# A change to a kernel

A Trainium2 kernel in Tile. Each change is traced through the code before it is run; then its result is given, and at the end why.

## The inputs

From the reference program:

~~~python
D_MODEL = 1024
BATCH = 1
SEQ = 2048
DEPTH = 1
GRID_W = 64
CTX_LEN = 256
D_MIX = D_MODEL
RET_DIM = 64
RET_WIDTH = D_MIX // 2
RET_HEADS = RET_WIDTH // RET_DIM
RWKV_DIM = 64
RWKV_WIDTH = D_MIX - RET_WIDTH
RWKV_HEADS = RWKV_WIDTH // RWKV_DIM
DECAY_LORA = 64
ICLR_LORA = 64
GATE_LORA = 128
CHUNK = 128
CONV_W = 3
N_EXPERTS = 16
EC_CAPACITY = 2
D_EXPERT = D_MODEL
ROPE_BASE = 10000.0
NORM_EPS = 1e-6
RWKV_GN_EPS = 64e-5
RET_COLS = 5 * RET_WIDTH
RWKV_SPLITS = (RWKV_WIDTH, RWKV_WIDTH, RWKV_WIDTH, DECAY_LORA, DECAY_LORA, ICLR_LORA, GATE_LORA, GATE_LORA)
RWKV_COLS = sum(RWKV_SPLITS)
D_IN = RET_COLS + RWKV_COLS
kernel_name = 'hybrid_retention_rwkv7_ecmoe_dit_layer'
_drawn_inputs = setup_inputs
def setup_inputs(seed: int = 0) -> dict:
    key = jax.random.key(seed)
    ks = jax.random.split(key, 24)
    nrm = lambda k, shape, s: s * jax.random.normal(k, shape, jnp.float32)
    L, D, W, E, F = DEPTH, D_MODEL, RWKV_WIDTH, N_EXPERTS, D_EXPERT
    return {
        'x': nrm(ks[0], (BATCH, SEQ, D), 1.0),
        'c': nrm(ks[1], (BATCH, D), 1.0),
        'ctx': nrm(ks[2], (BATCH, CTX_LEN, D), 1.0),
        'c_ctx': nrm(ks[3], (D,), 1.0),
        'w_mod': nrm(ks[4], (L, D, 6 * D), 0.5 * D ** -0.5),
        'b_mod': nrm(ks[5], (L, 6 * D), 0.02),
        'norm_gains': 1.0 + nrm(ks[6], (L, 4, D), 0.1),
        'w_in': nrm(ks[7], (L, D, D_IN), D ** -0.5),
        'rwkv_conv': jnp.array([0.3, 1.0, 0.3], jnp.float32)[None, :, None] + nrm(ks[8], (L, CONV_W, RWKV_COLS), 0.05),
        'rwkv_w0': jnp.linspace(-6.0, -1.0, W, dtype=jnp.float32) + nrm(ks[9], (L, 2, W), 0.1),
        'rwkv_w2': nrm(ks[10], (L, 2, DECAY_LORA, W), 0.5 * DECAY_LORA ** -0.5),
        'rwkv_a0': nrm(ks[11], (L, W), 0.1),
        'rwkv_a2': nrm(ks[12], (L, ICLR_LORA, W), 0.5 * ICLR_LORA ** -0.5),
        'rwkv_g2': nrm(ks[13], (L, 2, GATE_LORA, W), GATE_LORA ** -0.5),
        'rwkv_k_k': 0.85 + nrm(ks[14], (L, W), 0.05),
        'rwkv_k_a': 1.0 + nrm(ks[15], (L, W), 0.05),
        'rwkv_r_k': nrm(ks[16], (L, W), 0.1),
        'rwkv_lnx_w': 1.0 + nrm(ks[17], (L, W), 0.1),
        'rwkv_lnx_b': nrm(ks[18], (L, W), 0.02),
        'w_out': nrm(ks[19], (L, D_MIX, D), D_MIX ** -0.5),
        'w_router': nrm(ks[20], (L, D, E), D ** -0.5),
        'w_gate': nrm(ks[21], (L, E, D, F), D ** -0.5),
        'w_up': nrm(ks[22], (L, E, D, F), D ** -0.5),
        'w_down': nrm(ks[23], (L, E, F, D), F ** -0.5),
    }
def setup_inputs(seed=0):
    import zlib
    import numpy as np
    out = dict(_drawn_inputs(seed))
    spreads = {}
    factors = {'rwkv_lnx_b': 6.423}
    for name, (base, spread) in spreads.items():
        noise = np.random.default_rng([zlib.crc32(name.encode()), seed]).standard_normal(out[name].shape)
        drawn = base * np.exp(spread * noise) if base else spread * noise
        out[name] = __import__('jax').numpy.asarray(drawn.astype(out[name].dtype))
    for name, factor in factors.items():
        out[name] = (out[name] * factor).astype(out[name].dtype)
    return out
~~~

## The kernel

This version passes the check below. Parts that the changes do not touch are left out, as marked.

~~~python
from contextlib import ExitStack
import numpy as np
import concourse.bass as bass
import concourse.tile as tile
from concourse import mybir
from concourse._compat import with_exitstack
F32 = mybir.dt.float32
F32R = mybir.dt.float32r
BF16 = mybir.dt.bfloat16
I32 = mybir.dt.int32
AF = mybir.ActivationFunctionType
OP = mybir.AluOpType
AX = mybir.AxisListType
PSUM = bass.MemoryType.PSUM
D = 1024
T = 2048
TC = 256
HD = 64
W = 512
KT = 8
RET = 2560
# ... lines 22 to 25 left out
P_CONV, P_W0, P_A0, P_KK, P_KA, P_RK, P_G, P_B = 0, 48, 56, 60, 64, 68, 72, 80
P_N = 96
def constants():
    f = np.float32
    c = {}
    c["ident"] = np.eye(128, dtype=f)
    blk = np.zeros((128, 128), f)
    blk[:64, :64] = 1
    blk[64:, 64:] = 1
    c["blk"] = blk
    c["centre"] = (np.eye(128, dtype=f) - blk / f(64)).astype(f)
# ... lines 37 to 65 left out
class K:
    pass
@with_exitstack
def body(ctx: ExitStack, tc, a, out, scratch, stop=None, only=None):
    nc = tc.nc
    g = K()
    consts = ctx.enter_context(tc.tile_pool(name="consts", bufs=1))
    ident = consts.tile([128, 128], F32, name="ident")
    nc.sync.dma_start(out=ident, in_=a["c_ident"])
# ... lines 75 to 80 left out
    prm = consts.tile([128, P_N], F32, name="prm")
# ... lines 82 to 84 left out
    g.r, g.nkk, g.b, g.km = (scratch(n, [4, 128, NTOK]) for n in ("s_r", "s_nkk", "s_b", "s_km"))
    g.sf, g.sb = (scratch(n, [4, 128, NTOK]) for n in ("s_sf", "s_sb"))
    g.v = scratch("s_v", [NTOK, W])
    g.g = scratch("s_g", [2, T, W])
    g.bon = scratch("s_bon", [T, W])
    g.mod = scratch("s_mod", [4, D])
    g.kvf = scratch("s_kvf", [NTOK // 128, 128, 256])
    g.rb = scratch("s_rb", [T // 128, 128, 256])
    g.ret = scratch("s_ret", [NTOK, RET])
    g.hT = scratch("s_hT", [NTOK // 128, 128, 2, KT, 128], F32R)
# ... lines 95 to 100 stand in the diff
        with ExitStack() as es:
            u = K()
            big = es.enter_context(tc.tile_pool(name="ub", bufs=2))
            one = es.enter_context(tc.tile_pool(name="u1", bufs=1))
            u.wp = es.enter_context(tc.tile_pool(name="uw", bufs=2))
            u.blk = one.tile([128, 128], F32, name="blk")
            nc.sync.dma_start(out=u.blk, in_=a["c_blk"])
            u.centre = one.tile([128, 128], F32, name="centre")
            nc.sync.dma_start(out=u.centre, in_=a["c_centre"])
            u.pps = pps = es.enter_context(tc.tile_pool(name="up", bufs=1, space=PSUM))
            csk = one.tile([128, KT, 2], F32, name="csk")
# ... lines 112 to 119 left out
            craw = pool.tile([16, 128], F32, name="craw")
            nc.sync.dma_start(out=craw[0:8, :], in_=a["c"].rearrange("o (n c) -> (o n) c", c=128))
            nc.sync.dma_start(out=craw[8:16, :], in_=a["c_ctx"].rearrange("(n c) -> n c", c=128))
            wm = []
            for j in range(2):
                wm.append(pool.tile([128, KT, 256], F32, name="wm", bufs=2))
                nc.sync.dma_start(out=wm[j], in_=wv[:, :, 256 * j:256 * j + 256])
            raw = pool.tile([128, 128], F32, name="praw")
            nc.vector.memset(raw, 0.0)
            def rows(r0, src, n):
                nc.gpsimd.dma_start(out=raw[r0:r0 + n, :], in_=src.rearrange("o (n c) -> (o n) c", c=128))
            rows(P_G, gains[0:1, :], 8)
            rows(P_B, b_mod[:, 0:2048], 16)
            cv = a["rwkv_conv"].rearrange("l t n -> (l t) n")
            for t in range(3):
                rows(P_CONV + 16 * t, cv[t:t + 1, 0:1664], 13)
                nc.gpsimd.dma_start(out=raw[P_CONV + 16 * t + 13:P_CONV + 16 * t + 14, 0:64], in_=cv[t:t + 1, 1664:1728])
                rows(P_CONV + 16 * t + 14, cv[t:t + 1, 1728:1984], 2)
            w0 = a["rwkv_w0"].rearrange("l t n -> (l t) n")
            for t in range(2):
                rows(P_W0 + 4 * t, w0[t:t + 1, :], 4)
            for r0, name in ((P_A0, "rwkv_a0"), (P_KK, "rwkv_k_k"), (P_KA, "rwkv_k_a"), (P_RK, "rwkv_r_k")):
                rows(r0, a[name], 4)
            def normed(src, n, rows):
                xt = one.tile([128, D], F32, name="hx", bufs=3)
                for r0, ap in rows:
                    nc.sync.dma_start(out=xt[r0:r0 + ap.shape[0], :], in_=ap)
                junk = one.tile([128, D], BF16, name="hjunk")
                ss = one.tile([128, 1], F32, name="hss", bufs=4)
                nc.scalar.activation(junk[:n], xt[:n], AF.Square, accum_out=ss[:n])
                nc.scalar.activation(ss[:n], ss[:n], AF.Sqrt, scale=1.0 / D, bias=eps1[:n])
                nc.vector.reciprocal(ss[:n], ss[:n])
                nc.vector.tensor_scalar(xt[:n], xt[:n], ss[:n], None, op0=OP.mult)
                return xt
# ... lines 154 to 160 stand in the diff
                nc.scalar.activation(h[:, :m], src, AF.Identity, scale=s1[:, k, s:s + 1], bias=sh1[:, k, s:s + 1])
                nc.scalar.copy(out=hi, in_=h[:, :m])
                nc.vector.tensor_sub(lo, h[:, :m], hi.bitcast(F32))
            def steps(segs):
                c0 = 0
                for s, t0, n in merged(segs):
                    for o in range(0, n, 256):
                        yield s, t0 + o, min(256, n - o), c0 + 1 + o
                    c0 += n + 2
            def merged(segs):
                r = []
                for s, t0, n in segs:
                    if r and r[-1][0] == s and r[-1][1] + r[-1][2] == t0:
                        r[-1] = (s, r[-1][1], r[-1][2] + n)
                    else:
                        r.append((s, t0, n))
                return r
            def tiles_of(s, t0, m):
                src = ctx_d if s else x_d
                return [normed(src, 128, [(0, src[t0 + j:t0 + j + 128, :])]) for j in range(0, m, 128)]
            def new():
                return (big.tile([128, KT, WIDTH], F32R, name="hi"), big.tile([128, KT, WIDTH], F32R, name="lo"))
            def edges(segs, hi, lo):
                c0 = 0
                for s, t0, n in merged(segs):
                    for tok, col in ((t0 - 1, c0), (t0 + n, c0 + 1 + n)):
                        for i, dst in enumerate((hi, lo)):
                            if s or tok < 0 or tok >= T:
                                hv = zero
                            else:
                                hv = halo[:, :, i, HALOS[tok]:HALOS[tok] + 1].bitcast(F32)
                            nc.vector.tensor_copy(dst[:, :, col:col + 1], hv)
                    c0 += n + 2
            def store(s, t0, m, c, hi, lo):
                for j in range(0, m, 128):
# ... lines 196 to 214 stand in the diff
                                 pt[:, 0:16].rearrange("p (s k) -> p s k", s=2))
            hi, lo = new()
            wait = pool.tile([128, KT, 768], F32, name="wait")
            spot = lambda s, t0: 0 if s else 256 + t0
            for s, t0, m, c in steps(PARTS[0]):
                xs = tiles_of(s, t0, m)
                for k in range(KT):
                    o = spot(s, t0)
                    nc.vector.tensor_copy(wait[:, k, o:o + m], turned(xs, 128, k)[:, :m])
            hx = normed(x_d, 4, [(0, x_d[511:513, :]), (2, x_d[1279:1281, :])])
            pt = pps.tile([128, 512], F32, name="pz", bufs=2)
            for j in range(8):
                if j >= 2:
                    wm.append(pool.tile([128, KT, 256], F32, name="wm", bufs=2))
# ... lines 229 to 242 stand in the diff
            nc.vector.tensor_add(sh1, pv[:, 0:8], bb[:, 0:8, None].to_broadcast([128, 8, 2]))
            nc.vector.tensor_add(s1, pv[:, 8:16], bb[:, 8:16, None].to_broadcast([128, 8, 2]))
            nc.vector.tensor_scalar(s1, s1, 1.0, None, op0=OP.add)
            nc.vector.tensor_mul(s1, s1, prm[:, P_G:P_G + 8, None].to_broadcast([128, 8, 2]))
            nc.vector.tensor_scalar(u.nk_k, prm[:, P_KK:P_KK + 4], -1.0, None, op0=OP.mult)
            nc.vector.tensor_scalar(u.ka1, prm[:, P_KA:P_KA + 4], -1.0, 1.0, op0=OP.mult, op1=OP.add)
            for k in range(KT):
                modulated(turned([hx], 4, k)[:, :4], k, 0, halo[:, k, 0, :], halo[:, k, 1, :], 4)
            edges(PARTS[0], hi, lo)
            for s, t0, m, c in steps(PARTS[0]):
                for k in range(KT):
                    o = spot(s, t0)
                    modulated(wait[:, k, o:o + m], k, s, hi[:, k, c:c + m], lo[:, k, c:c + m], m)
            for s, t0, m, c in steps(PARTS[0]):
                store(s, t0, m, c, hi, lo)
            pp.close()
            u.tp = es.enter_context(tc.tile_pool(name="ut", bufs=1))
            u.csk = csk
# ... lines 261 to 266 stand in the diff
                    if j and len(merged(segs)) > 1:
# ... lines 268 to 278 stand in the diff
            cols = slice(2048 + 256 * j, 2048 + 256 * j + 256)
            acc = u.tp.tile([128, 256], F32, name="macc")
            for k in range(KT):
                if k % MK == 0:
                    wk = u.tp.tile([128, MK, 256], F32, name="mw", bufs=2)
                    nc.gpsimd.dma_start(out=wk, in_=w_mod.rearrange("(k p) n -> p k n", p=128)[:, k:k + MK, cols])
                w = wk[:, k % MK, :]
                if k == 0:
                    nc.vector.tensor_scalar(acc, w, u.csk[:, k, 0:1], None, op0=OP.mult)
                else:
# ... lines 289 to 301 stand in the diff
        ntok = sum(p[2] for p in pieces)
        offs = [sum(p[2] for p in pieces[:i]) for i in range(NP)]
        def weights(*cols):
            h = wp.tile([128, KT, 256], F32R, name="whi")
            l = wp.tile([128, KT, 256], F32R, name="wlo")
            n = sum(m for _, m in cols)
            for k in range(0, KT, 2):
                raw = wp.tile([128, 2, 256], F32, name="wraw", bufs=2)
                o = 0
                for c, m in cols:
                    nc.sync.dma_start(out=raw[:, :, o:o + m], in_=wv[:, k:k + 2, c:c + m])
                    o += m
                nc.scalar.copy(out=h[:, k:k + 2, :n], in_=raw[:, :, :n])
                nc.vector.tensor_sub(l[:, k:k + 2, :n], raw[:, :, :n], h[:, k:k + 2, :n].bitcast(F32))
            return h, l
        def col_of(s, t0):
            return T + t0 if s else t0
        base_p = tp
        def conv(w, wc, m, pi, prow, dst):
            h, l = w
            s, t0, n, c0 = pieces[pi]
            for o in range(0, n, 256):
                ps = pps.tile([128, 258], F32, name="pu", bufs=3)
# ... lines 325 to 331 stand in the diff
                t1 = base_p.tile([128, 256], F32, name="cv1", bufs=2)
                nc.scalar.activation(t1[:m], ps[:m, 1:257], AF.Copy, scale=w_[1])
# ... lines 334 to 339 stand in the diff
        lw = tp.tile([128, 2, W], F32, name="lw")
        w2 = a["rwkv_w2"].rearrange("l t r n -> (l t r) n")
        nc.sync.dma_start(out=lw[:, 0, :], in_=w2)
# ... lines 343 to 439 stand in the diff
        nc.vector.reciprocal(rn[:, :n], rn[:, :n])
# ... lines 441 to 447 stand in the diff
        nc.vector.tensor_scalar(t[:, :n], ic, prm[:, P_KA + hp:P_KA + hp + 1], u.ka1[:, hp:hp + 1],
                                op0=OP.mult, op1=OP.add)
        nc.gpsimd.tensor_mul(km, t[:, :n], k)
        nc.sync.dma_start(out=g.km[hp, :, c:c + n], in_=km)
    if not only:
        columns_phase()
    if stop == "u":
        return
# ... lines 456 to 464 stand in the diff
        def __init__(self, engine):
            self.engine = engine
        def __getattr__(self, name):
            return in_order(getattr(self.engine, name))
    vec, act, pool = Ordered(nc.vector), Ordered(nc.scalar), Ordered(nc.gpsimd)
    def rwkv():
        with ExitStack() as es:
            one = es.enter_context(tc.tile_pool(name="s1", bufs=1))
            pps = es.enter_context(tc.tile_pool(name="sp", bufs=1, space=PSUM))
# ... lines 474 to 476 left out
            offs = [sc[:, 256:320], sc[:, 320:384]]
# ... lines 478 to 489 left out
            H = [slice(0, 64), slice(64, 128)]
            hc = lambda h: slice(64 * h, 64 * h + 64)
            v16 = lambda x: x.rearrange("p (n t) -> p n t", t=C)
            END = object()
            ended = []
            def fill(n):
                for i in range(n):
                    step = next(columns, END)
                    if step is END:
                        ended.append(True)
# ... lines 500 to 503 left out
            class Job:
                def __init__(self, d, col, rows, store, is_ctx, last):
                    self.d, self.col, self.rows, self.store, self.ctx, self.last = d, col, rows, store, is_ctx, last
# ... lines 507 to 519 left out
                def loads_b(self):
                    col = self.col
                    self.bk = one.tile([128, 8, 4, C], F32, name="bk")
                    for z in range(2):
                        for src, o in ((g.b, 3 * z), (g.km, 1 + z)):
                            for m in range(2):
                                t0 = col + 128 * m + 64 * z
                                nc.sync.dma_start(out=self.bk[:, m:8:2, o, :],
                                                  in_=src[:, :, t0:t0 + C].rearrange("h p t -> p h t"))
                def decays(self):
                    d, rev, cum, ar = self.d, self.rev, self.cum, self.ar
                    e_all, e_before, e_end = ((slice(0, 64), slice(1, 65), 0) if d else
                                              (slice(1, 65), slice(0, 64), 64))
                    for i in range(2):
                        h5 = slice(512 * i, 512 * i + 512)
                        vec.tensor_tensor_scan(rev(cum[:, h5]), start, rev(cum[:, h5]), 0.0, OP.mult, OP.add)
# ... lines 536 to 538 left out
                    cv = v16(cum)
                    act.activation(e[:, :, e_all], cv, AF.Exp, scale=-DECAY_RATE)
                    act.activation(cv, cv, AF.Exp, scale=DECAY_RATE)
# ... lines 542 to 558 left out
                def product(self, m, q):
# ... lines 560 to 563 left out
                    ps = [pps.tile([128, 4, 128], F32, name="pA", bufs=2) for _ in range(2)]
                    for s in range(4):
                        for hh in range(2):
                            mm(ps[hh][:, s, 0:64 * nz], self.bkv[H[hh], s, m, q, :],
                               self.av[H[hh], s, 2 * m + q, 0:nz, :], start=True, stop=True)
                    for z in range(nz):
                        for hh in range(2):
                            o = self.rb[m, q][:, hh:8:2, :] if z else self.ab[:, q, m, hh:8:2, :]
                            vec.tensor_mul(o, ps[hh][:, :, 64 * z:64 * z + 64],
                                                 mask[:, None, 64 * z:64 * z + 64].to_broadcast([128, 4, 64]))
                def corners(self, q):
# ... lines 575 to 579 left out
                    if q:
                        self.ma = ma = self.e[:, 512:768].rearrange("p (t j) -> p t j", j=16)
                        rj = (lambda x: x[:, :, ::-1]) if d else (lambda x: x)
                        vec.tensor_scalar(ma, rj(xp[:, :, 0:16]), half[:, 0:1], None, op0=OP.mult)
                        vec.scalar_tensor_tensor(ma, rj(xp[:, :, 16:32]), half[:, 1:2], ma, op0=OP.mult, op1=OP.add)
# ... lines 585 to 588 left out
                def inverses(self, j0, j1):
                    ma, dm = self.ma, self.dm
                    for j in range(j0, j1):
# ... lines 592 to 594 left out
                        nc.gpsimd.tensor_mul(tv, ma[:, j + 1:16, j:j + 1].to_broadcast(sh),
                                         dm[:, j:j + 1, 0:j + 1].to_broadcast(sh))
                        nc.gpsimd.tensor_add(dm[:, j + 1:16, 0:j + 1], dm[:, j + 1:16, 0:j + 1], tv)
                def off_diagonal(self, q):
                    x = self.ab[H[q], q].rearrange("p m h t -> p (m h) t")
                    nc.gpsimd.tensor_mul(x, x, offs[self.d][H[q], None, :].to_broadcast([64, 16, 64]))
                def spread(self, dst, q):
                    if dst is Dn and not q:
                        self.dx = self.e[:, 0:512].rearrange("p (z t j) -> p z t j", z=2, j=16)
                        for i in range(2):
                            vec.tensor_scalar(self.dx[:, i], self.dm, half[:, i:i + 1], None, op0=OP.mult)
                    for b2 in range(2):
                        r0 = 64 * q + 32 * b2
                        o = dst[r0:r0 + 32].rearrange("p u (y z t) -> p t y z u", y=2, z=2)[:, :, b2]
                        i_ = self.dx[r0:r0 + 32].rearrange("p z t j -> p j z t" if dst is Dn else "p z t j -> p t z j")
                        vec.transpose(out=self.rev(o), in_=i_[:, :, :, ::-1] if self.d else i_)
                def values(self):
                    self.uv = one.tile([128, 2, 2, W], F32, name="uv", bufs=2)
                    for q in range(2):
                        for m in range(2):
                            c = 2 * m + q
                            nc.sync.dma_start(out=self.uv[64 * (1 - q):64 * (1 - q) + 64, q, m, :],
                                              in_=self.rows[64 * c:64 * c + 64, :])
                    self.bkt = {}
                def copies_a(self):
                    self.at = one.tile([128, 2, 4, 128], F32, name="at")
                    for m in range(2):
                        ps = pps.tile([128, 4, 128], F32, name="pD", bufs=2)
                        for s in range(4):
                            turn(ps[:, s, :], self.av[:, s, 2 * m:2 * m + 2, 0, :], ident)
                        act.copy(out=self.at[:, m], in_=ps)
                def copies_b(self, m, q):
                    t = self.bkt[m, q] = one.tile([128, 512], F32, name="bkt", bufs=7).rearrange("p (s t) -> p s t", s=4)
                    ps = pps.tile([128, 4, 128], F32, name="pD", bufs=2)
                    for s in range(4):
                        turn(ps[:, s, :], self.bkv[:, s, m, q, :], ident)
                    act.copy(out=t, in_=ps)
                def solve(self):
# ... lines 633 to 640 left out
                    for m in range(2):
                        ps = unit(lambda o, q, h: mm(o, ab[H[1 - q], q, m, h, :], uv[H[1 - q], q, m, hc(h)],
                                                     start=True, stop=True), m)
                        f0[m] = one.tile([128, 8, C], F32, name="f0", bufs=2)
                        act.copy(out=f0[m], in_=ps)
                        yield
                    for m in range(2):
                        ps = unit(lambda o, q, h: mm(o, ab[H[q], q, m, h, :], Dn[H[q], 8 * m + h, :],
                                                     start=True, stop=True), m)
                        qt[m] = one.tile([128, 8, C], F32, name="qt", bufs=2)
                        act.copy(out=qt[m], in_=ps)
                        yield
                    for it in range(3):
                        for m in range(2):
# ... lines 655 to 657 left out
                            ps = unit(lambda o, q, h: mm(o, qt[m][H[q], h, :], x[H[q], h, :], start=True, stop=True), m)
                            vec.tensor_add(y[m], ps, Dt[:, 8 * m:8 * m + 8, :])
                            yield
                    for m in range(2):
                        ps = unit(lambda o, q, h: mm(o, y[m][H[q], h, :], f0[m][H[q], h, :], start=True, stop=True), m)
                        for q in range(2):
                            act.copy(out=uv[H[q], q, m, :], in_=ps[H[q]].rearrange("p h t -> p (h t)"))
                        yield
                    self.pt = {}
                    for m in self.o2:
                        self.pt[m] = one.tile([128, 2, 4, C], F32, name="ptt", bufs=3)
                        for q in range(2):
                            ps = pps.tile([128, 4, 128], F32, name="pD", bufs=2)[:, :, 0:C]
                            for s in range(4):
                                for hh in range(2):
                                    mm(ps[H[hh], s, :], self.at[H[q], m, s, 64 * hh:64 * hh + 64],
                                       y[m][H[q], 2 * s + hh, :], start=True, stop=True)
                            act.copy(out=self.pt[m][:, q], in_=ps)
                        yield
                def chain(self):
                    d, uv = self.d, self.uv
                    by_hh = lambda x: x.rearrange("p (s h t) -> p h s t", h=2, t=C)
                    pus, pys, pz = (pc[:, 0, 0], pc[:, 1, 0]), (pc[:, 1, 1], pc[:, 2, 0]), pc[:, 0, 1]
                    for m in self.o2:
                        for q in self.o2:
                            c = 2 * m + q
                            z = Z[d]
                            if z is not None:
                                for h in range(8):
                                    s, hh = h // 2, h % 2
                                    mm(pus[hh][H[q], s, :], self.pt[m][H[hh], q, s, :], z[H[hh], s, :],
# ... lines 689 to 692 left out
                            yield
                            if not (self.last and c == (0 if d else 3)):
                                for h in range(8):
                                    s, hh = h // 2, h % 2
                                    mm(pz[H[hh], s, :], self.bkt[m, q][:, s, 64 * hh:64 * hh + 64],
                                       uv[:, q, m, hc(h)], start=True, stop=True)
                                zn = one.tile([128, 4, C], F32, name=f"z{d}", bufs=2)
                                wb = self.w[:, :, c:c + 1].to_broadcast([128, 4, C])
                                if z is None:
                                    vec.tensor_mul(zn, pz, wb)
                                else:
                                    vec.tensor_add(zn, pz, z)
# ... lines 705 to 720 left out
            for i in range(9):
                for d in range(2):
                    if i == 0:
                        t0, col = T, T
                        y0 = None
                    else:
                        t0 = col = NB * (8 - i) if d else NB * (i - 1)
# ... lines 728 to 758 left out
            for j, job in enumerate(jobs):
                nxt = ahead(jobs[j + 1]) if j + 1 < len(jobs) else {}
# ... lines 761 to 791 left out
    def out_weights(stage):
# ... lines 793 to 795 left out
        for k in range(KT):
            for j in range(2):
                js = slice(512 * j, 512 * j + 512)
                raw = stage()
# ... lines 800 to 805 left out
    def ret_columns(es, held, stage):
        wp = held.enter_context(tc.tile_pool(name="rw", bufs=KT, side="right"))
        pool = held.enter_context(tc.tile_pool(name="rp", bufs=2, side="right"))
        pps = es.enter_context(tc.tile_pool(name="rps", bufs=1, space=PSUM))
# ... lines 810 to 824 left out
            ps = pps.tile([128, 2, 4, HD], F32, name="pr", bufs=1)
# ... lines 826 to 843 left out
        def weights(raw):
            hi, lo = wp.tile([128, W], F32R, name="rwh"), wp.tile([128, W], F32R, name="rwl")
            act.copy(out=hi, in_=raw)
            vec.tensor_sub(lo, raw, hi.bitcast(F32))
            return hi, lo
# ... lines 849 to 859 left out
        nxt, raws = [], []
        for n, (j, kind, i) in enumerate(todo):
            if nxt:
                w, nxt = nxt, []
# ... lines 864 to 867 left out
            ps = pps.tile([128, W], F32, name="pr", bufs=1)
            for k in range(KT):
# ... lines 870 to 880 left out
                if j < 4 and 0 <= lead + RAWS < KT:
                    raws.append(raw_weights(j + 1, lead + RAWS, pool.tile([128, W], F32, name="rwr", bufs=RAWS)))
# ... lines 883 to 909 left out
    g.acc = scratch("s_acc", [T, D])
    def out_phase():
        with ExitStack() as es:
            one = es.enter_context(tc.tile_pool(name="o1", bufs=1, reuse_waits="tile"))
            two = es.enter_context(tc.tile_pool(name="o2", bufs=2, reuse_waits="tile"))
            pps = es.enter_context(tc.tile_pool(name="op", bufs=1, space=PSUM))
# ... lines 916 to 925 left out
            rows = {n: one.tile([128, D], F32, name="row_" + n) for n in ("gt", "sh2", "sc2")}
# ... lines 927 to 935 left out
                gain = one.tile([128, D], F32, name="xt")
                nc.sync.dma_start(out=gain, in_=bcast(gains[1:2, :], D))
                vec.tensor_mul(rows["gt"], rows["gt"], gain)
# ... lines 939 to 945 left out
            def squares(x, n):
                sq = one.tile([128, HD * n], F32, name="sq%d" % n)
# ... lines 948 to 964 left out
            class Chunk:
# ... lines 966 to 978 left out
                def scores(self):
# ... lines 980 to 984 left out
                    for hh in range(2):
# ... lines 986 to 988 left out
                        self.sm.append(one.tile([128, 2, 4, 128], F32, name="sm", bufs=4))
                        vec.tensor_mul(self.sm[hh], ps[:, None].to_broadcast([128, 2, 4, 128]), rm[:, :, hh])
                def loads(self):
# ... lines 992 to 998 left out
                    bon = one.tile([128, W], F32, name="bon", bufs=2)
# ... lines 1000 to 1006 left out
                    py = pps.tile([128, 2, 512], F32, name="py", bufs=1)
# ... lines 1008 to 1028 left out
                def gates(self):
                    _, _, ys, bon, gs = self.parts
# ... lines 1031 to 1034 left out
                def wkv(self):
                    _, _, ys, bon, gs = self.parts
# ... lines 1037 to 1067 left out
                    self.x = one.tile([128, D], F32, name="xt")
# ... lines 1069 to 1078 left out
                        vec.scalar_tensor_tensor(self.t[:, js], pm, ss[:, 0:1], rows["gt"][:, js], op0=OP.mult, op1=OP.mult)
# ... lines 1080 to 1157 left out
    if only == "o":
        with tc.tile_pool(name="ws", bufs=4) as ws:
            for _ in out_weights(lambda: ws.tile([128, 512], F32, name="bkt")):
# ... lines 1161 to 1171 left out
    E_ = 16
    CAP = 256
    LAST = 4
    def moe_phase():
        with ExitStack() as es:
# ... lines 1177 to 1181 left out
            with tc.tile_pool(name="tk", bufs=1) as one, tc.tile_pool(name="tkp", bufs=1, space=PSUM) as pps:
# ... lines 1183 to 1196 left out
                    ps = pps.tile([16, 4, 128], F32, name="pr", bufs=2)
# ... lines 1198 to 1236 left out
                gt = one.tile([128, 256], F32, name="gt")
# ... lines 1238 to 1258 left out
                offs = one.tile([128, 1], F32, name="offs")
# ... lines 1260 to 1262 left out
                    ps = pps.tile([128, 128], F32, name="pr", bufs=2)
# ... lines 1264 to 1266 left out
    def weights(es):
        wp = es.enter_context(tc.tile_pool(name="ew", bufs=3))
        hp_ = es.enter_context(tc.tile_pool(name="eh", bufs=5))
        gate_w = a["w_gate"].rearrange("l e (k p) f -> p (l e) k f", p=128)
        up_w = a["w_up"].rearrange("l e (k p) f -> p (l e) k f", p=128)
        down_w = a["w_down"].rearrange("l e (k p) d -> p (l e) k d", p=128)
        def sources():
            for e in range(E_):
                for j in range(4):
                    for w in (gate_w, up_w):
                        yield w[:, e, :, 256 * j:256 * j + 256], KT
                for j in range(4):
                    yield down_w[:, e, 2 * j:2 * j + 2, :], 2
        left = sources()
        def take(engine, load=nc.sync.dma_start):
            src, n = next(left)
            v = lambda x: x.rearrange("p (a b) -> p a b", a=n)
            raw = wp.tile([128, 2048], F32, name="ewr")
            load(out=v(raw), in_=src)
            h = hp_.tile([128, 2048], F32R, name="ewh")
            l = hp_.tile([128, 2048], F32R, name="ewl")
            for i in range(2):
                s = slice(1024 * i, 1024 * i + 1024)
                nc.scalar.copy(out=h[:, s], in_=raw[:, s])
                engine.tensor_sub(l[:, s], raw[:, s], h[:, s].bitcast(F32))
            return v(h), v(l)
        return take
    def experts(es, aux, pos, slots, first, take):
        two = es.enter_context(tc.tile_pool(name="e2", bufs=2))
        pps = es.enter_context(tc.tile_pool(name="ep", bufs=1, space=PSUM))
# ... lines 1297 to 1311 left out
        def chosen():
            st = K()
            st.idx, st.gate, st.x = [], [], []
            st.hi = two.tile([128, KT, CAP], F32R, name="xh")
            st.lo = two.tile([128, KT, CAP], F32R, name="xl")
            return st
        def choose(st, e, oh, j):
# ... lines 1319 to 1326 left out
            gate = two.tile([128, 1], F32, name=f"gate{j}")
# ... lines 1328 to 1374 left out
        for e in range(E_):
            late = e >= E_ - LAST
            nxt = chosen() if e + 1 < E_ else None
            hh = two.tile([128, KT, CAP], F32R, name="hh", bufs=1)
            hl = two.tile([128, KT, CAP], F32R, name="hl", bufs=1)
            for j in range(4):
                wg, wu = split(), split()
                for i in range(2):
# ... lines 1383 to 1386 left out
                    sg = two.tile([128, CAP], F32, name="sg")
# ... lines 1388 to 1442 left out
def kernel(**inputs):
# ... lines 1444 to 1446 left out
    arrays, args = {}, {}
    for name in INS:
        arr = np.ascontiguousarray(inputs[name])
        arrays[f"in_{name}_dram"] = arr
        args[name] = nc.dram_tensor(f"in_{name}_dram", arr.shape, mybir.dt.from_np(arr.dtype),
                                    kind="ExternalInput").ap()
    for name, arr in CONSTS.items():
        arrays[f"const_{name}_dram"] = arr
        args["c_" + name] = nc.dram_tensor(f"const_{name}_dram", arr.shape, mybir.dt.from_np(arr.dtype),
# ... lines 1456 to 1463 left out
~~~

## The check

Each version is built for the chip and then run in the instruction-level simulator with its race detector on. The run must end, and the outputs must be finite and agree with the reference within bounds. A version can fail by a data race, a semaphore race, a deadlock, NaN or inf, wrong values, a read of memory that it has not written, or a refusal by the build. The simulator fills memory that was never written with NaN and refuses most reads of bytes that still belong to an earlier tile. Tile gives a tile its slot at its first write; tiles of one tag take their slots in the order in which the code first writes them, while other ready work may be reordered; a deadlock over slots is found when the kernel is built. The race detector takes semaphore waits and drains, with what follows from them, as order. Queue order serves between TensorE's matmuls and transposes, except in the row-tile case below; on another engine it does not order a compute instruction's write after an earlier compute instruction's read, whatever the distance. It also counts as data races, when nothing orders them, two engines on one PSUM bank and 32-partition quadrant, reads included; two matmuls from different row tiles of one tiling mode into one bank and quadrant; and two Pool instructions in which different Q7 cores both read or both write the same 16 partitions, the cores being counted from each operand's start partition. A wait on an engine's compute instruction covers its earlier compute instructions. Most reads of SBUF or PSUM bytes last written under another tensor's name are refused, padding included.

## Change 1, to the kernel above

~~~diff
--- before.py
+++ after.py
@@ -95,6 +95,10 @@
     def bcast(ap, n):
         return bass.AP(tensor=ap.tensor, offset=ap.offset, ap=[[0, 128], [1, n]])
     PARTS = [[(1, 0, 256), (0, 0, 512)], [(0, 512, 512), (0, 1024, 256)], [(0, 1280, 512), (0, 1792, 256)]]
+    def in_order(op):
+        return lambda *args, **kw: tc.keep_in_program_order(op(*args, **kw))
+    mm, turn = in_order(nc.tensor.matmul), in_order(nc.tensor.transpose)
+    DONE = object()
     HALOS = {511: 0, 512: 1, 1279: 2, 1280: 3}
     WIDTH = 772
     def columns_phase():
@@ -154,7 +158,7 @@
             def turned(tiles, n, k):
                 pt = pps.tile([128, 512], F32, name="ht", bufs=2)
                 for i, xt in enumerate(tiles):
-                    nc.tensor.transpose(pt[:, i * n:(i + 1) * n], xt[:n, 128 * k:128 * k + 128], ident[:n, :n])
+                    turn(pt[:, i * n:(i + 1) * n], xt[:n, 128 * k:128 * k + 128], ident[:n, :n])
                 return pt
             def modulated(src, k, s, hi, lo, m):
                 h = one.tile([128, 512], F32, name="hh", bufs=2)
@@ -196,19 +200,19 @@
                     n_ = ((T if s else 0) + t0 + j) // 128
                     for i, x in enumerate((hi, lo)):
                         nc.gpsimd.dma_start(out=g.hT[n_, :, i], in_=x[:, :, c + j:c + j + 128])
-            def prepare(segs):
-                hi, lo = new()
+            def prepare(segs, hi, lo):
                 edges(segs, hi, lo)
                 for s, t0, m, c in steps(segs):
                     xs = tiles_of(s, t0, m)
+                    yield
                     for k in range(KT):
                         modulated(turned(xs, 128, k)[:, :m], k, s, hi[:, k, c:c + m], lo[:, k, c:c + m], m)
+                        yield
                     store(s, t0, m, c, hi, lo)
-                return hi, lo
             zero = one.tile([128, KT, 1], F32, name="zero")
             nc.vector.memset(zero, 0.0)
             pt = pps.tile([128, 512], F32, name="pz", bufs=2)
-            nc.tensor.transpose(pt[:, 0:16], craw, ident[:16, :16])
+            turn(pt[:, 0:16], craw, ident[:16, :16])
             cs = pool.tile([128, 16], F32, name="cs")
             nc.scalar.activation(cs, pt[:, 0:16], AF.Sigmoid)
             nc.vector.tensor_mul(csk.rearrange("p k s -> p s k"), cs.rearrange("p (s k) -> p s k", s=2),
@@ -229,14 +233,14 @@
                     nc.sync.dma_start(out=wm[j], in_=wv[:, :, 256 * j:256 * j + 256])
                 ps = pps.tile([128, 258], F32, name="pu", bufs=3)
                 for k in range(KT):
-                    nc.tensor.matmul(ps[0:2, 0:256], csk[:, k, :], wm[j][:, k, :], start=(k == 0), stop=(k == KT - 1))
+                    mm(ps[0:2, 0:256], csk[:, k, :], wm[j][:, k, :], start=(k == 0), stop=(k == KT - 1))
                 mrow = pool.tile([2, 256], F32, name="mrow2", bufs=2)
                 nc.vector.tensor_copy(mrow, ps[0:2, 0:256])
                 for i in range(2):
-                    nc.tensor.transpose(pt[:, 4 * j + 2 * i:4 * j + 2 * i + 2], mrow[:, 128 * i:128 * i + 128],
+                    turn(pt[:, 4 * j + 2 * i:4 * j + 2 * i + 2], mrow[:, 128 * i:128 * i + 128],
                                         ident[:2, :2])
             pr = pps.tile([128, 512], F32, name="pz", bufs=2)
-            nc.tensor.transpose(pr[:, 0:128], raw, ident)
+            turn(pr[:, 0:128], raw, ident)
             nc.vector.tensor_copy(prm, pr[:, 0:P_N])
             pv = pt[:, 0:32].rearrange("p (j s) -> p j s", s=2)
             bb = prm[:, P_B:P_B + 16]
@@ -261,6 +265,7 @@
             lnb = u.tp.tile([128, W], F32, name="lnb")
             nc.sync.dma_start(out=lnb, in_=bcast(a["rwkv_lnx_b"], W))
             u.lnb = lnb
+            rows_ = mod_rows(u, range(16))
             for i, segs in enumerate(PARTS):
                 pieces, c0 = [], 0
                 for j, (s, t0, n) in enumerate(segs):
@@ -268,11 +273,15 @@
                         c0 += 2
                     pieces.append((s, t0, n, c0))
                     c0 += n
-                nxt = []
-                u_cols(u, hi, lo, pieces, lambda: nxt.append(prepare(PARTS[i + 1])) if i + 1 < len(PARTS) else None)
+                nxt, prep = None, iter(())
+                if i + 1 < len(PARTS):
+                    nxt = new()
+                    prep = prepare(PARTS[i + 1], *nxt)
+                u_cols(u, hi, lo, pieces, prep, rows_)
                 if nxt:
-                    hi, lo = nxt[0]
-                    mod_rows(u, range(8 * i, 8 * i + 8))
+                    hi, lo = nxt
+            for _ in rows_:
+                pass
     MK = 2
     def mod_rows(u, pieces):
         for j in pieces:
@@ -289,13 +298,15 @@
                     nc.vector.scalar_tensor_tensor(acc, w, u.csk[:, k, 0:1], acc, op0=OP.mult, op1=OP.add)
             row = u.tp.tile([1, 256], F32, name="mrow")
             nc.sync.dma_start(out=row, in_=b_mod[:, cols])
+            yield
             ps = u.pps.tile([128, 512], F32, name="ht", bufs=2)
-            nc.tensor.matmul(ps[0:1, 0:256], ones1, acc, start=True, stop=True)
+            mm(ps[0:1, 0:256], ones1, acc, start=True, stop=True)
             nc.vector.tensor_add(row, ps[0:1, 0:256], row)
             nc.sync.dma_start(out=g.mod[j // 4:j // 4 + 1, 256 * (j % 4):256 * (j % 4) + 256], in_=row)
+            yield
     ones1 = consts.tile([128, 1], F32, name="ones1")
     nc.vector.memset(ones1, 1.0)
-    def u_cols(u, hi, lo, pieces, between):
+    def u_cols(u, hi, lo, pieces, prep, rows):
         wp, tp, pps, lnb = u.wp, u.tp, u.pps, u.lnb
         wv = w_in.rearrange("(k p) n -> p k n", p=128)
         NP = len(pieces)
@@ -325,7 +336,7 @@
                 cs_ = slice(c0 + o, c0 + o + 258)
                 for k in range(KT):
                     for j, (x, y) in enumerate(((h, hi), (l, hi), (h, lo))):
-                        nc.tensor.matmul(ps[:m], x[:, k, wc:wc + m], y[:, k, cs_],
+                        mm(ps[:m], x[:, k, wc:wc + m], y[:, k, cs_],
                                          start=(k == 0 and j == 0), stop=(k == KT - 1 and j == 2))
                 w_ = [prm[:m, P_CONV + 16 * t + prow:P_CONV + 16 * t + prow + 1] for t in range(3)]
                 d = dst[:m, o:o + 256]
@@ -334,6 +345,20 @@
                 t2 = base_p.tile([128, 256], F32, name="cv2", bufs=2)
                 nc.vector.scalar_tensor_tensor(t2[:m], ps[:m, 0:256], w_[0], t1[:m], op0=OP.mult, op1=OP.add)
                 nc.vector.scalar_tensor_tensor(d, ps[:m, 2:258], w_[2], t2[:m], op0=OP.mult, op1=OP.add)
+        tasks = []
+        def run(task):
+            next(task, None)
+            settle()
+            tasks.append(task)
+        def settle():
+            for t in list(tasks):
+                if next(t, DONE) is DONE:
+                    tasks.remove(t)
+            next(prep, None)
+            next(rows, None)
+        def finish():
+            while tasks:
+                settle()
         iclr = tp.tile([128, 4, 768], F32, name="iclr")
         sub = ExitStack()
         tp = sub.enter_context(tc.tile_pool(name="ul", bufs=1, reuse_waits="tile"))
@@ -343,97 +368,111 @@
         nc.sync.dma_start(out=lw[0:64, 1, :], in_=a["rwkv_a2"].rearrange("l r n -> (l r) n"))
         g2 = tp.tile([128, 2, W], F32, name="g2")
         nc.sync.dma_start(out=g2, in_=a["rwkv_g2"].rearrange("l t r n -> r (l t) n"))
-        wt = weights((RET + 1536, 128), (RET + 1664, 64))
-        for pi, (s, t0, n, _) in enumerate(pieces):
+        def rates(wt, pi, tp):
+            s, t0, n, _ = pieces[pi]
             tw = tp.tile([128, 512], F32, name="tw", bufs=2)
             conv(wt, 0, 128, pi, 12, tw)
             nc.scalar.activation(tw[:, :n], tw[:, :n], AF.Tanh)
             al = tp.tile([128, 512], F32, name="al", bufs=2)
             conv(wt, 128, 64, pi, 13, al)
+            yield
             for hp in range(4):
                 cs_ = slice(128 * hp, 128 * hp + 128)
                 for d, dst in enumerate((g.sf, g.sb)):
                     ps = pps.tile([128, 512], F32, name="pz", bufs=2)
-                    nc.tensor.matmul(ps[:, :n], lw[64 * d:64 * d + 64, 0, cs_], tw[64 * d:64 * d + 64, :n],
-                                     start=True, stop=True)
+                    mm(ps[:, :n], lw[64 * d:64 * d + 64, 0, cs_], tw[64 * d:64 * d + 64, :n], start=True, stop=True)
                     sg = tp.tile([128, 512], F32, name="sg", bufs=3)
                     nc.scalar.activation(sg[:, :n], ps[:, :n], AF.Sigmoid,
                                          bias=prm[:, P_W0 + 4 * d + hp:P_W0 + 4 * d + hp + 1])
                     c = col_of(s, t0)
                     nc.scalar.dma_start(out=dst[hp, :, c:c + n], in_=sg[:, :n])
                 ps = pps.tile([128, 512], F32, name="pz", bufs=2)
-                nc.tensor.matmul(ps[:, :n], lw[0:64, 1, cs_], al[0:64, :n], start=True, stop=True)
+                mm(ps[:, :n], lw[0:64, 1, cs_], al[0:64, :n], start=True, stop=True)
                 nc.scalar.activation(iclr[:, hp, offs[pi]:offs[pi] + n], ps[:, :n], AF.Sigmoid,
                                      bias=prm[:, P_A0 + hp:P_A0 + hp + 1])
+                if hp % 2:
+                    yield
+        def gate(wt, pi, d, tp):
+            s, t0, n, _ = pieces[pi]
+            sg = tp.tile([128, 512], F32, name="sg", bufs=3)
+            conv(wt, 128 * d, 128, pi, 14 + d, sg)
+            nc.scalar.activation(sg[:, :n], sg[:, :n], AF.Sigmoid)
+            yield
+            for j in range(0, n, 128):
+                ps = pps.tile([128, 512], F32, name="pz", bufs=2)
+                mm(ps, sg[:, j:j + 128], g2[:, d, :], start=True, stop=True)
+                gt = tp.tile([128, 512], F32, name="gt", bufs=2)
+                nc.scalar.copy(out=gt, in_=ps)
+                nc.scalar.dma_start(out=g.g[d, t0 + j:t0 + j + 128, :], in_=gt)
+        wt = weights((RET + 1536, 128), (RET + 1664, 64))
+        for pi in range(NP):
+            run(rates(wt, pi, tp))
         wt = weights((RET + 1728, 256))
-        for pi, (s, t0, n, _) in enumerate(pieces):
-            if s:
-                continue
-            for d in range(2):
-                sg = tp.tile([128, 512], F32, name="sg", bufs=3)
-                conv(wt, 128 * d, 128, pi, 14 + d, sg)
-                nc.scalar.activation(sg[:, :n], sg[:, :n], AF.Sigmoid)
-                for j in range(0, n, 128):
-                    ps = pps.tile([128, 512], F32, name="pz", bufs=2)
-                    nc.tensor.matmul(ps, sg[:, j:j + 128], g2[:, d, :], start=True, stop=True)
-                    gt = tp.tile([128, 512], F32, name="gt", bufs=2)
-                    nc.scalar.copy(out=gt, in_=ps)
-                    nc.scalar.dma_start(out=g.g[d, t0 + j:t0 + j + 128, :], in_=gt)
+        for pi in range(NP):
+            for d in range(2 if not pieces[pi][0] else 0):
+                run(gate(wt, pi, d, tp))
+        finish()
         sub.close()
         sub = ExitStack()
         tp = sub.enter_context(tc.tile_pool(name="uk", bufs=1, reuse_waits="tile"))
         blocks = [(nm, hp) for hp in range(4) for nm in "krv"]
         base = {"r": 0, "k": 512, "v": 1024}
         kms, rks = {}, {}
+        def column(wt, j, nm, hp, pi):
+            s, t0, n, _ = pieces[pi]
+            c = col_of(s, t0)
+            at = slice(offs[pi], offs[pi] + n)
+            cv = tp.tile([128, 512], F32, name="cv", bufs=3)
+            conv(wt, 128 * j, 128, pi, base[nm] // 128 + hp, cv)
+            if nm == "k":
+                yield from k_piece(u, cv[:, :n], iclr[:, hp, at], kms[hp][:, at], hp, c, n, tp, pps)
+            elif nm == "r":
+                nc.sync.dma_start(out=g.r[hp, :, c:c + n], in_=cv[:, :n])
+                nc.vector.scalar_tensor_tensor(rks[hp][:, at], cv[:, :n], prm[:, P_RK + hp:P_RK + hp + 1],
+                                               kms[hp][:, at], op0=OP.mult, op1=OP.mult)
+            else:
+                yield
+                hcols = slice(128 * hp, 128 * hp + 128)
+                major = lambda x: x.rearrange("(i p) c -> p i c", p=128)
+                ps = pps.tile([128, 4, 128], F32, name="pz", bufs=2)
+                for i in range(n // 128):
+                    mm(ps[:, i, :], cv[:, 128 * i:128 * i + 128], u.centre, start=True, stop=True)
+                vt = tp.tile([128, 4, 128], F32, name="gt", bufs=2)
+                nc.scalar.copy(out=vt[:, :n // 128], in_=ps[:, :n // 128])
+                nc.scalar.dma_start(out=major(g.v[c:c + n, hcols]), in_=vt[:, :n // 128])
+                if s:
+                    return
+                ps = pps.tile([128, 512], F32, name="pz", bufs=2)
+                mm(ps[:, :n], u.blk, rks[hp][:, at], start=True, stop=True)
+                nc.vector.tensor_mul(cv[:, :n], ps[:, :n], cv[:, :n])
+                yield
+                ps = pps.tile([128, 4, 128], F32, name="pz", bufs=2)
+                for i in range(n // 128):
+                    turn(ps[:, i, :], cv[:, 128 * i:128 * i + 128], ident)
+                bt = tp.tile([128, 4, 128], F32, name="gt", bufs=2)
+                nc.vector.tensor_add(bt[:, :n // 128], ps[:, :n // 128],
+                                     lnb[:, None, hcols].to_broadcast([128, n // 128, 128]))
+                nc.scalar.dma_start(out=major(g.bon[c:c + n, hcols]), in_=bt[:, :n // 128])
         for bi in range(0, 12, 2):
-            if bi == 6:
-                between()
             wt = weights(*[(RET + base[nm] + 128 * hp, 128) for nm, hp in blocks[bi:bi + 2]])
             for j in range(2):
                 nm, hp = blocks[bi + j]
                 if nm == "k":
                     kms[hp] = tp.tile([128, 768], F32, name="km")
                     rks[hp] = tp.tile([128, 768], F32, name="rk")
-                for pi, (s, t0, n, _) in enumerate(pieces):
-                    if nm == "r" and s:
-                        continue
-                    c = col_of(s, t0)
-                    cv = tp.tile([128, 512], F32, name="cv", bufs=2)
-                    conv(wt, 128 * j, 128, pi, base[nm] // 128 + hp, cv)
-                    km = kms[hp][:, offs[pi]:offs[pi] + n]
-                    if nm == "k":
-                        k_piece(u, cv[:, :n], iclr[:, hp, offs[pi]:offs[pi] + n], km, hp, c, n, tp, pps)
-                    elif nm == "r":
-                        nc.sync.dma_start(out=g.r[hp, :, c:c + n], in_=cv[:, :n])
-                        nc.vector.scalar_tensor_tensor(rks[hp][:, offs[pi]:offs[pi] + n], cv[:, :n],
-                                                       prm[:, P_RK + hp:P_RK + hp + 1], km, op0=OP.mult, op1=OP.mult)
-                    else:
-                        hcols = slice(128 * hp, 128 * hp + 128)
-                        major = lambda x: x.rearrange("(i p) c -> p i c", p=128)
-                        ps = pps.tile([128, 4, 128], F32, name="pz", bufs=2)
-                        for i in range(n // 128):
-                            nc.tensor.matmul(ps[:, i, :], cv[:, 128 * i:128 * i + 128], u.centre, start=True, stop=True)
-                        vt = tp.tile([128, 4, 128], F32, name="gt", bufs=2)
-                        nc.scalar.copy(out=vt[:, :n // 128], in_=ps[:, :n // 128])
-                        nc.scalar.dma_start(out=major(g.v[c:c + n, hcols]), in_=vt[:, :n // 128])
-                        if s:
-                            continue
-                        ps = pps.tile([128, 512], F32, name="pz", bufs=2)
-                        nc.tensor.matmul(ps[:, :n], u.blk, rks[hp][:, offs[pi]:offs[pi] + n], start=True, stop=True)
-                        nc.vector.tensor_mul(cv[:, :n], ps[:, :n], cv[:, :n])
-                        ps = pps.tile([128, 4, 128], F32, name="pz", bufs=2)
-                        for i in range(n // 128):
-                            nc.tensor.transpose(ps[:, i, :], cv[:, 128 * i:128 * i + 128], ident)
-                        bt = tp.tile([128, 4, 128], F32, name="gt", bufs=2)
-                        nc.vector.tensor_add(bt[:, :n // 128], ps[:, :n // 128],
-                                             lnb[:, None, hcols].to_broadcast([128, n // 128, 128]))
-                        nc.scalar.dma_start(out=major(g.bon[c:c + n, hcols]), in_=bt[:, :n // 128])
+                for pi in range(NP):
+                    if nm != "r" or not pieces[pi][0]:
+                        run(column(wt, j, nm, hp, pi))
+        finish()
+        for _ in prep:
+            pass
         sub.close()
     def k_piece(u, k, ic, km, hp, c, n, tp, pps):
         sq = tp.tile([128, 512], F32, name="sq", bufs=2)
         nc.scalar.activation(sq[:, :n], k, AF.Square, scale=prm[:, P_KK + hp:P_KK + hp + 1])
+        yield
         ps = pps.tile([128, 512], F32, name="pz", bufs=2)
-        nc.tensor.matmul(ps[:, :n], u.blk, sq[:, :n], start=True, stop=True)
+        mm(ps[:, :n], u.blk, sq[:, :n], start=True, stop=True)
         rn = tp.tile([128, 512], F32, name="rn", bufs=2)
         nc.scalar.activation(rn[:, :n], ps[:, :n], AF.Sqrt)
         nc.vector.tensor_scalar(rn[:, :n], rn[:, :n], 1e-12, None, op0=OP.max)
@@ -441,7 +480,7 @@
         nk = tp.tile([128, 512], F32, name="nk", bufs=2)
         nc.vector.scalar_tensor_tensor(nk[:, :n], k, u.nk_k[:, hp:hp + 1], rn[:, :n], op0=OP.mult, op1=OP.mult)
         nc.sync.dma_start(out=g.nkk[hp, :, c:c + n], in_=nk[:, :n])
-        b = tp.tile([128, 512], F32, name="b", bufs=2)
+        b = tp.tile([128, 512], F32, name="b")
         nc.vector.scalar_tensor_tensor(b[:, :n], nk[:, :n], -1.0, ic, op0=OP.mult, op1=OP.mult)
         nc.sync.dma_start(out=g.b[hp, :, c:c + n], in_=b[:, :n])
         t = tp.tile([128, 512], F32, name="sq", bufs=2)
@@ -456,9 +495,6 @@
     C = 64
     NB = 256
     g.y = scratch("s_y", [2, T, W])
-    def in_order(op):
-        return lambda *args, **kw: tc.keep_in_program_order(op(*args, **kw))
-    mm, turn = in_order(nc.tensor.matmul), in_order(nc.tensor.transpose)
     SLOTS = 14
     RAWS = 3
     class Ordered:
~~~

### Trace

1. The hunks in order.
 - Hunk 1 moves `in_order`, `mm`, `turn` up and adds `DONE`.
 - Hunk 2 makes `turned` (PSUM tag "ht") use `turn`.
 - Hunk 3 makes `prepare` a generator over a passed `hi, lo`.
 - Hunk 4 puts the modulation matmuls and transposes ("pu", "pz") through `mm`/`turn`.
 - Hunk 5 creates `rows_ = mod_rows(u, range(16))` once, calls `new()` early, passes `prep` and `rows_` to `u_cols`, and drains `rows_` at the end.
 - Hunk 6 gives `mod_rows` two yields per piece (tags "macc", "mw", "mrow", "ht").
 - Hunk 7 adds `tasks`, `run`, `settle`, `finish`.
 - Hunk 8 splits the rate, gate and column work into generators (tags "tw", "al", "sg", "gt", "cv", "km", "rk", "pz"); "cv" goes from 2 to 3 buffers.
 - Hunk 9 gives `k_piece` a yield after `sq`; "b" goes from 2 to 1 buffer.
 - Hunk 10 removes the old `in_order` definition.

2. Names. `mm` and `turn` are defined before `columns_phase()` is called, and `DONE` is a closure name of `body`. In `u_cols`, the parameter `rows` is the generator and no helper named `rows` is called there. `tp` is rebound twice in `u_cols`, but `rates(wt, pi, tp)` and `gate(wt, pi, d, tp)` take it as an argument; `column` uses the closure `tp`, which is "uk" during all its steps because `finish()` precedes `sub.close()`. Names hold.

3. `mod_rows`. Does any single-buffer tile block itself? `acc` is written before the first yield and read by `mm(ps[0:1, 0:256], ones1, acc, ...)` in the next step; the following piece's `acc` comes only after that read in code order. "ht" is allocated and evacuated inside one step, so it never spans a yield. Sixteen pieces are covered as before, and `for _ in rows_: pass` ends the rest. Closed.

4. `prepare`. For i = 0, `new()` takes the second slots of "hi" and "lo". For i = 1, it takes the slots of `PARTS[0]`, whose last readers are convs already issued by `u_cols` of i = 0. `xs` holds at most two "hx" tiles across yields (m ≤ 256) out of 3. `for _ in prep: pass` runs before the tiles are used by the next `u_cols`. Closed.

5. Rates and gates, tag "sg" with 3 buffers. Could a held gate tile starve the transient ones? With NP = 2, `run(rates 0)` does conv 0. `run(rates 1)` does conv 1, then hp 0,1 of piece 0. `run(gate 0)` writes a held "sg", then hp 2,3 of piece 0 and hp 0,1 of piece 1 use transient "sg" tiles in the two remaining slots. `run(gate 1)` holds a second, leaving one slot for hp 2,3 of piece 1, then gate 0's second step frees its tile. Slots come from a free pool, so at most 3 are live. "tw" and "al" hold 2 live of 2. All `iclr` writes precede the columns through `finish()`. Closed.

6. Columns, tag "cv" with 3 buffers. Parts 1 and 2 run k0, k1, r0, r1, v0, v1, then k0 of the next hp. A v task keeps its `cv` for two settles, a k task for one. At `run(k0')`, live tiles are v0, v1 and k0': three. Then settle finishes v0, so k1' has a slot. "gt" and "pz" are not held across a yield. Closed for slots.

7. Columns, data order of `kms`. The reader is in the "r" branch: `nc.vector.scalar_tensor_tensor(rks[hp][:, at], cv[:, :n], prm[...], kms[hp][:, at], ...)`, with no yield before it, so it is issued by the first `next(task, None)` of `run`. The writer is `nc.gpsimd.tensor_mul(km, t[:, :n], k)` at the end of `k_piece`, after its `yield`. Does the writer always come first in the code? `run` is `next(task, None)`, then `settle()`, then `tasks.append(task)`, so a task's second step comes in the settle of the next `run`, after that next task's first step.
 - Parts 1 and 2 (both pieces with s = 0): run(k0) does conv and sq of k0. run(k1) does conv and sq of k1, then k0's second step writes `kms[:, offs0]`. run(r0) reads `kms[:, offs0]`, written; its settle then runs k1's second step. run(r1) reads `kms[:, offs1]`, written. Good.
 - Part 0: `PARTS[0] = [(1, 0, 256), (0, 0, 512)]`, so offs = [0, 256], pieces[0] has s = 1. The filter `if nm != "r" or not pieces[pi][0]` drops r0.

8. The first trip of part 0 by hand: bi = 0, blocks ("k", 0) and ("r", 0), one weight load. run(k0): conv, sq; settle finds `tasks` empty; tasks = [k0]. run(k1): conv, sq of the 512-token piece; settle runs k0's second step, writing `kms[0][:, 0:256]`; tasks = [k1]. Then j = 1, with no settle in between, and r0 is skipped. run(r1): its first `next` does the conv and then reads `kms[0][:, 256:768]`. Only afterwards does `settle()` resume k1, whose last lines write `kms[0][:, 256:768]`. Does an earlier line write those columns? `kms[hp] = tp.tile([128, 768], ...)` writes nothing, and k0 wrote columns 0 to 255 only. Does `weights` or the r branch settle tasks? Neither does.

9. Can the scheduler put the write first? Dependencies come from the order in which instructions are traced; the read is traced first, so the Pool write becomes a write after that read and must wait for it. The tile has its slot from k0's write, so the read addresses columns 256 to 767 of a tile just opened in "uk", an area with no write under the name `km`. The bytes are NaN fill or those of an earlier tile, such as one of "ul". This repeats in kind for later hp values of part 0. The result goes to `rks`, then through `u.blk` to `g.bon`.

10. Remaining places. `rks[hp][:, at]` is read in v's second step, long after r's single step. "b" with one buffer is written and sent within one step. `conv` uses `wt` only in each task's first step, so the two "whi" slots suffice. Nothing there fails earlier.

11. Weighing. The slot arrangements close. The read of `kms[0][:, 256:768]` ahead of its writer is fixed by the traced order and occurs on every schedule, in the first block of the first part. The forecast is a read of bytes not written under that tile, met before any NaN or wrong number reaches an output.

Verdict before the run: it reads memory that it has not written, or goes out of bounds (chance of passing: 3 in 100).

### Result

The version read memory that it had not written, or went out of bounds.

~~~text
RuntimeError: Attempt to read data for sbuf tensor km_1235 (id: 196) accessed memory that's potentially conflicting with
  - wait_141 (line 221, id: 26)
  - lw_597 (line 365, id: 98)
~~~

## Trying a fix

Step 8 found this fault: `km_1235` is the first `kms[0]`, read before its writer, and `wait_141` and `lw_597` are earlier tiles whose bytes lie there. The repair must trace the `rks` product after the pending k step, yet before v reads `rks`; the one tried here defers the product.

~~~diff
--- before.py
+++ after.py
@@ -429,4 +429,5 @@
             elif nm == "r":
                 nc.sync.dma_start(out=g.r[hp, :, c:c + n], in_=cv[:, :n])
+                yield
                 nc.vector.scalar_tensor_tensor(rks[hp][:, at], cv[:, :n], prm[:, P_RK + hp:P_RK + hp + 1],
                                                kms[hp][:, at], op0=OP.mult, op1=OP.mult)
~~~

With the `yield`, `run(r1)` settles k1, writing `kms`, before r1's product is traced in `run(v0)`. In part 0, v1 reads `rks` only in the next run's settle; in the other parts v0 reads it in `run(v1)`. An r task now holds its "cv" for one settle, but the peak stays at three, v0, v1 and k0', then v1, k0' and k1'. The main risk is a later fault that the early stop hid. Chance of passing: 88 in 100.

The patched version passed the check.

The run confirms the `yield` in the simulator; it was not run on a chip. The patch cures the fault, giving up only the r product's place in the task's first step, so r holds its "cv" for a settle. Swapping `next(task, None)` and `settle()` in `run` would also trace k1's second step before r1's read (not run), but for every task it would take the next task's first step out from between the task's first two steps, which is the stagger that the change set out to make. "only in the next run's settle" fails for the last hp, where `finish()` settles v1.

## Why change 1 failed

Tile takes dependencies from the order in which the code is traced, and the stated check refuses bytes last written under another tensor's name. Before the change `k_piece` was a plain call, so every piece of `km` was written before the r loop began. A chip would be harmed too (not run): the traced code multiplies stale bytes into `rks`, which feeds `g.bon`.

The trace in hindsight. The forecast was right. Step 8 decided it, walking the first part's tasks by hand; step 9 fixed the traced order. Step 1's hunk numbers do not match the diff, which has twelve hunks and not ten. The result settles step 9's open choice between "NaN fill or those of an earlier tile" in favour of earlier tiles, and supports its guess of one from "ul". Step 6 covered slots only for parts 1 and 2, and step 4 did not count PSUM or SBUF space; the patched version passed with the same buffer counts.

To carry over. When straight-line code becomes staggered generator tasks, list for each step the tiles it reads and check that the writer's step has already been issued, also in the iteration where a filter skips a task and shortens the distance.
